# A change to a kernel

A Trainium2 kernel in Tile. Each change is traced through the code before it is run; then its result is given, and at the end why.

## The inputs

From the reference program:

~~~python
D_MODEL = 1024
BATCH = 1
SEQ = 512
DEPTH = 1
D_MIX = D_MODEL
D_ATTN = D_MIX // 2
D_SSM = D_MIX - D_ATTN
ATTN_HEADS = 4
ATTN_QK_DIM = D_ATTN // (2 * ATTN_HEADS)
ATTN_V_DIM = D_ATTN // ATTN_HEADS
SSM_GROUP_WIDTH = 16
SSM_GROUPS = D_SSM // SSM_GROUP_WIDTH
SSM_STATE = 64
D_IN_PROJ = 3 * D_ATTN + D_SSM
N_EXPERTS = 32
TOP_K = 4
D_FF = D_MODEL
SWIGLU_LIMIT = 7.0
SWIGLU_ALPHA = 1.702
Q_BLOCK = 128
MOE_BLOCK = 128
RMS_EPS = 1e-6
DT_MIN = 1e-3
DT_MAX = 1e-1
MASK_VALUE = -1e30
kernel_name = 'hybrid_diffattn_s5_moe_block'
~~~

The reference program's inputs, by name, type and shape:

~~~text
x: float32 [1, 512, 1024]
c: float32 [1, 1024]
w_ada: float32 [1, 1024, 6144]
b_ada: float32 [1, 6144]
norm1_g: float32 [1, 1024]
w_in: float32 [1, 1024, 2048]
lq1: float32 [1, 64]
lk1: float32 [1, 64]
lq2: float32 [1, 64]
lk2: float32 [1, 64]
subln_g: float32 [1, 128]
ssm_a_re: float32 [1, 32, 64]
ssm_a_im: float32 [1, 32, 64]
ssm_log_dt: float32 [1, 32]
ssm_b_re: float32 [1, 32, 64, 16]
ssm_b_im: float32 [1, 32, 64, 16]
ssm_c_re: float32 [1, 32, 16, 64]
ssm_c_im: float32 [1, 32, 16, 64]
ssm_d: float32 [1, 512]
w_glu: float32 [1, 512, 512]
b_glu: float32 [1, 512]
w_out: float32 [1, 1024, 1024]
norm2_g: float32 [1, 1024]
w_router: float32 [1, 1024, 32]
b_router: float32 [1, 32]
w1: float32 [1, 32, 1024, 2048]
b1: float32 [1, 32, 2048]
w2: float32 [1, 32, 1024, 1024]
b2: float32 [1, 32, 1024]
final_g: float32 [1024]
~~~

## The kernel

This version passes the check below. Parts that the changes do not touch are left out, as marked.

~~~python
import math
from contextlib import ExitStack
import concourse.bass as bass
import concourse.tile as tile
from concourse import mybir
from concourse._compat import with_exitstack
F32 = mybir.dt.float32
F32R = mybir.dt.float32r
BF16 = mybir.dt.bfloat16
I32 = mybir.dt.int32
U32 = mybir.dt.uint32
AF = mybir.ActivationFunctionType
OP = mybir.AluOpType
AX = mybir.AxisListType
DRAM = bass.MemoryType.DRAM
PSUM = bass.MemoryType.PSUM
P = 128
D = 1024
KT = 8
S = 512
NT = 4
H = 4
G = 32
GP = 16
CW = 16
T = 8
J = 64
NE = 32
FF = 1024
EPS = 1e-6
# ... lines 31 to 36 stand in the diff
TWO_PI = 2.0 * math.pi
PI_A = 6.28125
PI_B = float.fromhex('0x1.fb5p-10')
PI_C = TWO_PI - PI_A - PI_B
@with_exitstack
def decoder_block_kernel(ctx: ExitStack, tc: tile.TileContext, A, out, dbg=None, stop=99):
    nc = tc.nc
    V, ACT, PE, POOL, SP = nc.vector, nc.scalar, nc.tensor, nc.gpsimd, nc.sync
    def dump(name, ap):
        if dbg is not None and name in dbg:
            SP.dma_start(dbg[name], ap)
    cst = ctx.enter_context(tc.tile_pool(name="cst", bufs=1))
    ring = ctx.enter_context(tc.tile_pool(name="ring", bufs=1))
    drm = ctx.enter_context(tc.tile_pool(name="drm", bufs=1, space=DRAM))
    def raw_tile():
        return ring.tile([P, 2048], F32, name="raw", tag="raw", bufs=4)
    ident = cst.tile([P, P], F32, name="ident")
    ones = cst.tile([P, P], F32, name="ones")
    V.memset(ones, 1.0)
    h2_d = drm.tile([S, D], F32, name="h2_d")
    x1_d = drm.tile([S, D], F32, name="x1_d")
    mod_d = drm.tile([4, D], F32, name="mod_d")
    pre_ctx = ExitStack()
    pre = pre_ctx.enter_context(tc.tile_pool(name="pre", bufs=1))
    pp = pre_ctx.enter_context(tc.tile_pool(name="pp", bufs=1, space=PSUM))
# ... lines 62 to 71 left out
    def t4(*shape):
        return pre.tile([P] + list(shape or (D,)), F32, name="t4", tag="T4", bufs=3)
    def tt(o, a, b, op):
        V.tensor_tensor(o, a, b, op=op)
    def small(name):
        return pre.tile([P, GP], F32, name=name)
    def cmul(orr, oi, ar, ai, br, bi, t1):
        tt(t1, ai, bi, OP.mult)
        tt(orr, ar, br, OP.mult)
        tt(orr, orr, t1, OP.subtract)
# ... lines 82 to 84 left out
    jp = pre.tile([P, P], I32, name="jp", tag="T2", bufs=4)
    POOL.iota(jp, pattern=[[1, P]], base=0, channel_multiplier=-1)
    V.tensor_scalar(ident, jp, 0.0, None, op0=OP.is_equal)
# ... lines 88 to 125 left out
    ACT.activation(cs, c_col, AF.Tanh, scale=0.5)
    V.scalar_tensor_tensor(cs, cs, 1.0, c_col, op0=OP.add, op1=OP.mult)
    V.tensor_scalar(cs, cs, 0.5, None, op0=OP.mult)
    V.tensor_scalar(bsc, bsc, 1.0, None, op0=OP.add)
# ... lines 130 to 134 left out
    are, aim, bglu_col, sub_col = col2[:, 0:16], col2[:, 16:32], col2[:, 32:36], col2[:, 36:37]
    hbg = pre.tile([P, 4], F32, name="hbg")
    V.tensor_scalar(hbg, bglu_col, 0.5, None, op0=OP.mult)
# ... lines 138 to 151 left out
    sq = t4()
    for t in range(NT):
        ACT.activation(sq, xts[t], AF.Square, accum_out=ss[:, t:t + 1])
    V.tensor_scalar(ss, ss, 1.0 / D, EPS, op0=OP.mult, op1=OP.add)
    POOL.tensor_tensor(rstd, ss, mhalf, op=OP.pow)
# ... lines 157 to 159 left out
    def proj_weights(c0, permute=False):
# ... lines 161 to 163 left out
        wh, wl = hl_tile("A"), hl_tile("B" if permute else "A")
# ... lines 165 to 177 left out
    def proj_T(weights, evac):
        wh, wl = weights
        for f in range(2):
            ps = ps_mm()
# ... lines 182 to 191 left out
    def modulation(kp):
        ks = slice(2 * kp, 2 * kp + 2)
        pm = ps_mm()
# ... lines 195 to 214 left out
    def features(kp):
        hf2 = t4(2, 512)
        for k in (2 * kp, 2 * kp + 1):
# ... lines 218 to 224 left out
            for f in range(4):
                fs_ = slice((f % 2) * P, (f % 2 + 1) * P)
# ... lines 227 to 241 left out
    V.tensor_scalar(kk, kk, RND, None, op0=OP.subtract)
# ... lines 243 to 248 left out
    ACT.activation(ch, th, AF.Sin, scale=0.5)
# ... lines 250 to 295 left out
    def outer(dst, x, part, sign, q4, pw):
# ... lines 297 to 299 left out
        pb = (lambda z: pw[:, z].rearrange("p t g -> p g t")[:, gs, :, None].to_broadcast(sh))
# ... lines 301 to 314 left out
    FT = [hl_tile("B", F32) for _ in range(2)]
# ... lines 316 to 333 left out
    for i, n in enumerate(('ssm_c_re', 'ssm_c_im')):
# ... lines 335 to 337 left out
        pc = ps_tp()
# ... lines 339 to 367 left out
    V.tensor_reduce(ls, lp, axis=AX.X, op=OP.add)
# ... lines 369 to 371 left out
    V.tensor_scalar(lam1, lam1, LAMBDA_INIT, None, op0=OP.add)
# ... lines 373 to 376 left out
    sx = hl_tile("B", F32).rearrange("p (z g j) -> p z g j", z=2, j=J)
# ... lines 378 to 407 left out
        acc2 = hl_tile("A", F32) if b2 else pre.tile([P, 2048], F32, name="acc2", tag="xt", bufs=2)
# ... lines 409 to 422 left out
    def mod_rows(b2, acc2):
        for i in range(2):
            for n in range(2):
                ps = ps_mm()
# ... lines 427 to 434 left out
    def proj_v(half):
        wh, wl = proj_weights(1024 + 256 * half)
        for t in range(NT):
            ps = ps_mm()
            ts = slice(t * P, (t + 1) * P)
# ... lines 440 to 450 left out
    EE = [hl_tile("B", F32) for _ in range(2)]
# ... lines 452 to 454 left out
    M = [hl_tile("B", F32) for _ in range(2)]
# ... lines 456 to 461 left out
    for q4 in range(4):
# ... lines 463 to 467 left out
        ps = ps_sa()
# ... lines 469 to 490 left out
    mask = cst.tile([P, NT, NE], BF16, name="mask")
    Gt = cst.tile([P, NT, NE], F32, name="Gt")
    wo = A['w_out'][0].rearrange("(k p) n -> p k n", p=P)
    WOH, WOL = [], []
    def out_weights():
        for kp2 in range(4):
# ... lines 497 to 504 left out
            wh, wl = hl_tile("A"), hl_tile("B")
# ... lines 506 to 509 left out
    def attend(i, h, pr):
# ... lines 511 to 514 left out
        for m in range(2):
            sl = slice(64 * m, 64 * (m + 1))
            ps = ps_sa()
# ... lines 518 to 520 left out
            ACT.activation(pr[:, m, 0:nk], ps[:, 0:nk], AF.Exp, bias=mx[:, m:m + 1],
                           accum_out=sm2[:, m:m + 1])
# ... lines 523 to 530 left out
        aT = t2()
        ACT.activation(aT[:, 0:nk], pt[:, 0:nk], AF.Copy)
        return aT
    def attend_tile(i):
        pav = ps_sa()
        for h in range(H):
            if h % 2 == 0:
                pr2 = hl_tile("A", F32) if i < 2 else pre.tile([P, 2048], F32, name="pr", tag="xt", bufs=2)
                pr2 = pr2.rearrange("p (h m q) -> p h m q", h=2, m=2)
            aT = attend(i, h, pr2[:, h % 2])
# ... lines 541 to 546 left out
        for h in range(H):
            ACT.activation(o[:, h * P:(h + 1) * P], pav[:, h * P:(h + 1) * P], AF.Square,
                           accum_out=so[:, h:h + 1])
        V.tensor_scalar(so, so, 1.0 / P, EPS, op0=OP.mult, op1=OP.add)
        POOL.tensor_tensor(ro, so, mhalf, op=OP.pow)
# ... lines 552 to 561 left out
    def out_tile(t):
        ts = slice(t * P, (t + 1) * P)
# ... lines 564 to 567 left out
        pss = [ps_sa(), ps_sa()] if t % 2 else [ps_mm(), ps_mm()]
        for k in [4, 5, 6, 7, 0, 1, 2, 3]:
            wh, wl = WOH[k // 2][:, k % 2], WOL[k // 2][:, k % 2]
            for n in range(2):
                ns = slice(n * 512, (n + 1) * 512)
                PE.matmul(pss[n], mh[:, k, ts], wh[:, ns], start=(k == 4), stop=False)
                PE.matmul(pss[n], mh[:, k, ts], wl[:, ns], start=False, stop=False)
            for n in range(2):
                ns = slice(n * 512, (n + 1) * 512)
                PE.matmul(pss[n], ml[:, k, ts], wh[:, ns], start=False, stop=(k == 3))
        s2 = pre.tile([P, 2], F32, name="s2", tag="s2", bufs=2)
        for n in range(2):
            ns = slice(n * 512, (n + 1) * 512)
# ... lines 581 to 589 left out
        V.tensor_tensor(h2, h2, sh2, op=OP.add)
# ... lines 591 to 597 left out
        pg = ps_tp()
# ... lines 599 to 605 left out
        V.tensor_scalar(lg[:, 1], lg[:, 0], m8[:, 3:4], 0.0, op0=OP.is_gt, op1=OP.add,
                        accum_out=m8[:, 8:9])
# ... lines 608 to 615 left out
        V.scalar_tensor_tensor(lg[:, 4], lg[:, 4], 1.0, lg[:, 1], op0=OP.mult, op1=OP.mult,
                               accum_out=m8[:, 10:11])
# ... lines 618 to 620 left out
    def y_block(q4):
        ys = t4(512).rearrange("p (i a j) -> p i a j", a=2, j=J)
        for a in range(2):
            ps = ps_mm()
# ... lines 625 to 640 left out
    for k in range(4):
        SP.dma_start(wg_[:, 512 * k:512 * k + 512],
                     A['w_glu'][0, k * P:(k + 1) * P].rearrange("(g c) n -> c g n", c=CW))
    wg = hl_tile("A", F32)
    ACT.activation(wg.rearrange("p (k c g) -> p k g c", g=8, c=CW),
                   wg_.rearrange("p (k g c) -> p k g c", g=8, c=CW), AF.Copy)
    wg = wg.rearrange("p (k n) -> p k n", n=512)
    ms = [mod_sums(0)]
# ... lines 649 to 651 left out
    mod_rows(0, ms[0])
    ms.append(mod_sums(1))
    attend_tile(1)
    zt = pre.tile([P, 4, 512], F32, name="zt", tag="T8", bufs=1)
    for f in range(4):
        SP.dma_start(zt[:, f].rearrange("p (t j) -> p t j", t=T), y_d[f].rearrange("t f j -> f t j"))
    for f in range(2):
        ACT.activation(zt[:, 2 * f:2 * f + 2], zt[:, 2 * f:2 * f + 2], AF.Gelu_apprx_tanh)
    for f in range(4):
        ps = ps_mm()
        for k in range(4):
            PE.matmul(ps, wg[:, k, f * P:(f + 1) * P], zt[:, k], start=(k == 0), stop=(k == 3))
        sg = t4(512)
        ACT.activation(sg, ps, AF.Tanh, bias=hbg[:, f:f + 1], scale=0.5)
        V.tensor_scalar(sg, sg, 0.5, 0.5, op0=OP.mult, op1=OP.add)
        V.tensor_tensor(sg, sg, zt[:, f], op=OP.mult)
        sv = sg.rearrange("p (t j) -> p t j", t=T)
        ov = mh[:, 4 + f].rearrange("p (j t) -> p t j", t=T)
        ACT.activation(ov, sv, AF.Copy)
        V.tensor_tensor(ml[:, 4 + f].rearrange("p (j t) -> p t j", t=T), sv, ov.bitcast(F32),
                        op=OP.subtract)
    attend_tile(2)
    mod_rows(1, ms[1])
# ... lines 675 to 677 left out
    SP.dma_start(g1b, mod_d[0:1].to_broadcast([P, D]))
    rows = pre.tile([P, 2, D], F32, name="rows", tag="T8", bufs=1)
    gs2, sh2 = rows[:, 0], rows[:, 1]
    SP.dma_start(sh2, mod_d[1:2].to_broadcast([P, D]))
    SP.dma_start(gs2, A['norm2_g'].to_broadcast([P, D]))
    sc2 = t4()
    SP.dma_start(sc2, mod_d[2:3].to_broadcast([P, D]))
    V.scalar_tensor_tensor(gs2, sc2, 1.0, gs2, op0=OP.add, op1=OP.mult)
    for t in range(NT):
        out_tile(t)
    dump('G', Gt)
    pre_ctx.close()
    if stop <= 4:
        if dbg is not None:
            with tc.tile_pool(name="dd", bufs=1) as dd:
                for nme, dt_ in (('x1', x1_d), ('h2', h2_d)):
                    z = dd.tile([P, NT, D], F32, name="z" + nme)
# ... lines 695 to 793 stand in the diff
        return mo.tile([P, 2048], F32, name="raw2", tag="raw2", bufs=NRAW - 4)
    def w1_chunk(eidx, half, kp2):
        w = weight_tile()
        for i in range(2):
            SP.dma_start(w[:, i * D:(i + 1) * D].rearrange("p (u n) -> p u n", u=2),
                         w1v[eidx, :, 2 * kp2 + i, :, half * 512:(half + 1) * 512])
        return w
    def w2_chunk(eidx, kp2):
        w = weight_tile()
# ... lines 803 to 815 stand in the diff
        for t in range(NT):
# ... lines 817 to 842 stand in the diff
            xT = mo.tile([P, KT, 64], F32, name="xTl", tag="xTl", bufs=2)
            B.aT = mo.tile([P, KT, 64], F32, name="aTl", tag="aTl", bufs=2)
            pt = ps_m()
            for k in range(KT):
                PE.transpose(pt[:, k * 64:(k + 1) * 64], xg[0:64, k * P:(k + 1) * P], ident[0:64, 0:64])
            ACT.activation(xT, pt.rearrange("p (k q) -> p k q", q=64), AF.Copy)
        else:
            xT = mo.tile([P, 2, KT, P], F32R, name="xT", tag="xT", bufs=1)
            B.aT = mo.tile([P, 2, KT, P], F32R, name="aT", tag="aT", bufs=1)
            for hf in range(2):
                pt = ps_m()
                for k in range(4):
                    kk_ = 4 * hf + k
                    PE.transpose(pt[:, k * P:(k + 1) * P], xg[:, kk_ * P:(kk_ + 1) * P], ident)
                pv4 = pt.rearrange("p (k q) -> p k q", q=P)
                ks = slice(4 * hf, 4 * hf + 4)
                ACT.activation(xT[:, 0, ks], pv4, AF.Copy)
                V.tensor_tensor(xT[:, 1, ks], pv4, xT[:, 0, ks].bitcast(F32), op=OP.subtract)
        B.xT = xT
        return B
    selrow = {}
    for light in (False, True):
        sr_ = mo.tile([P, P], F32, name="selrow%d" % light)
        V.memset(sr_, 1.0)
        if light:
            V.memset(sr_[0:64, 64:128], 0.0)
            V.memset(sr_[64:128, 0:64], 0.0)
        selrow[light] = sr_
    def up_step(B, half, k, w, wh, wl, pss, first, last):
        hs = slice(half * 512, (half + 1) * 512)
        if B.light:
            if first:
                PE.matmul(pss[0], B.sel, b1t[:, hs], start=True, stop=False)
            for u in range(2):
                PE.matmul(pss[0][64 * u:64 * u + 64], B.xT[:, k], w[:, u * 512:(u + 1) * 512],
                          start=False, stop=last)
            return
        if first:
            for u in range(2):
                us = slice(64 * u, 64 * u + 64)
                PE.matmul(pss[u], B.sel[us], b1t[us, hs], start=True, stop=False)
        xh = B.xT[:, 0, k]
        for u in range(2):
            PE.matmul(pss[u], xh, wh[:, u * 512:(u + 1) * 512], start=False, stop=False)
            PE.matmul(pss[u], xh, wl[:, u * 512:(u + 1) * 512], start=False, stop=False)
        for u in range(2):
            PE.matmul(pss[u], B.xT[:, 1, k], wh[:, u * 512:(u + 1) * 512], start=False, stop=last)
    def act_half(B, half, pss):
        fs = slice(4 * half, 4 * half + 4)
        if B.light:
            gu = mo.tile([P, 512], F32, name="gu", tag="gu", bufs=1)
            ACT.activation(gu, pss[0], AF.Copy)
            pt = ps_m()
            for k in range(4):
                PE.transpose(pt[:, k * P:(k + 1) * P], gu[:, k * P:(k + 1) * P], ident)
            p4 = pt.rearrange("p (k u q) -> p u k q", u=2, q=64)
            gate_p, up_p = p4[:, 0], p4[:, 1]
            gm, um = (mo.tile([P, 512], F32, name=z, tag="am", bufs=4)[:, 0:256].rearrange("p (k q) -> p k q", q=64)
                      for z in ("gm", "um"))
            res = B.aT[:, fs]
        else:
            gate_p, up_p = pss
            gm = mo.tile([P, 512], F32, name="gm", tag="am", bufs=4)
            um = mo.tile([P, 512], F32, name="um", tag="am", bufs=4)
            res = um
        V.tensor_scalar(gm, gate_p, SWIGLU_LIMIT, None, op0=OP.min)
        V.tensor_scalar(um, up_p, SWIGLU_LIMIT, -SWIGLU_LIMIT, op0=OP.min, op1=OP.max)
        ACT.activation(gm, gm, AF.Gelu_apprx_sigmoid)
        V.scalar_tensor_tensor(res, um, 1.0, gm, op0=OP.add, op1=OP.mult)
        if not B.light:
            pt = ps_m()
            for k in range(4):
                PE.transpose(pt[:, k * P:(k + 1) * P], um[:, k * P:(k + 1) * P], ident)
            u4 = pt.rearrange("p (k q) -> p k q", q=P)
            hi, lo = B.aT[:, 0, fs, :], B.aT[:, 1, fs, :]
            ACT.activation(hi, u4, AF.Copy)
            V.tensor_tensor(lo, u4, hi.bitcast(F32), op=OP.subtract)
    def down_step(B, k, w, wh, wl, pss, first, last):
        if B.light:
            for n in range(2):
                PE.matmul(pss[0][64 * n:64 * n + 64], B.aT[:, k], w[:, n * 512:(n + 1) * 512],
                          start=first, stop=last)
            return
        for n in range(2):
            ns = slice(n * 512, (n + 1) * 512)
            PE.matmul(pss[n], B.aT[:, 0, k], wh[:, ns], start=first, stop=False)
            PE.matmul(pss[n], B.aT[:, 0, k], wl[:, ns], start=False, stop=False)
# ... lines 930 to 969 stand in the diff
                wk = [z[:, i * D:(i + 1) * D] for z in ws] + [None] * (3 - len(ws))
                for B, p2 in zip(blocks, pss):
                    if half == 2:
                        down_step(B, k, *wk, p2, k == 0, k == KT - 1)
                    else:
                        up_step(B, half, k, *wk, p2, k == 0, k == KT - 1)
            if kp2 == 3 and half < 2:
                acts[c + 1] = (half, pss)
            for f in hooks.get(c, ()):
                f()
            if c in acts:
                for B, p2 in zip(blocks, acts[c][1]):
                    act_half(B, acts[c][0], p2)
            if c == 11:
                for B, p2 in zip(blocks, pss):
                    gated(B, p2)
            yield
# ... lines 987 to 1021 stand in the diff
                continue
# ... lines 1023 to 1112 stand in the diff
        'b2', 'final_g']
def kernel(**inputs):
    import numpy as np
    import concourse.bacc as bacc
    from concourse.bass_utils import run_bass_kernel_spmd
    nc = bacc.Bacc("TRN2", target_bir_lowering=False, num_devices=1)
    arrays, aps = {}, {}
    for name in _INS:
        a = np.ascontiguousarray(inputs[name])
        arrays[f"in_{name}_dram"] = a
        aps[name] = nc.dram_tensor(f"in_{name}_dram", a.shape, mybir.dt.from_np(a.dtype),
                                   kind="ExternalInput").ap()
    out = nc.dram_tensor("out_0_dram", (1, S, D), F32, kind="ExternalOutput").ap()
    with tile.TileContext(nc) as tc:
# ... lines 1127 to 1129 left out
~~~

## The check

Each version is built for the chip and then run in the instruction-level simulator with its race detector on. The run must end, and the outputs must be finite and agree with the reference within bounds. A version can fail by a data race, a semaphore race, a deadlock, NaN or inf, wrong values, a read of memory that it has not written, or a refusal by the build. The simulator fills memory that was never written with NaN and refuses most reads of bytes that still belong to an earlier tile. Tile gives a tile its slot at its first write; tiles of one tag take their slots in the order in which the code first writes them, while other ready work may be reordered; a deadlock over slots is found when the kernel is built.

## Change 1, to the kernel above

~~~diff
--- before.py
+++ after.py
@@ -31,6 +31,7 @@
 SWIGLU_LIMIT = 7.0
 NHEAVY = 15
 LEAD = 6
+CUT = 9
 NRAW = 7
 LAMBDA_INIT = 0.8 - 0.6 * math.exp(-0.3 * 0)
 RND = 12582912.0
@@ -695,99 +696,42 @@
                     SP.dma_start(z, dt_.rearrange("(t p) d -> p t d", p=P))
                     dump(nme, z)
         return
-    mo = ctx.enter_context(tc.tile_pool(name="mo", bufs=1))
-    mp = ctx.enter_context(tc.tile_pool(name="mp", bufs=1, space=PSUM))
+    mo = ctx.enter_context(tc.tile_pool(name="mo", bufs=1, reuse_waits="tile"))
+    mp = ctx.enter_context(tc.tile_pool(name="mp", bufs=1, space=PSUM, reuse_waits="tile"))
     def ps_g():
         return mp.tile([P, 512], F32, name="pg", tag="pg", bufs=6)
     def ps_m():
         return mp.tile([P, 512], F32, name="pm", tag="pm", bufs=2)
     acc = mo.tile([P, NT, D], F32, name="acc")
-    wi = mo.tile([P, 896], I32, name="wi", tag="xg", bufs=2)
-    POOL.iota(wi, pattern=[[1, 896]], base=-384, channel_multiplier=-1)
-    tri = mo.tile([P, 896], BF16, name="tri", tag="xT", bufs=1)
+    wi = mo.tile([P, 256], I32, name="wi", tag="aT", bufs=1)
+    POOL.iota(wi, pattern=[[1, 256]], base=0, channel_multiplier=-1)
+    tri = mo.tile([P, 256], BF16, name="tri", tag="xT", bufs=1)
     V.tensor_scalar(tri, wi, 0.0, None, op0=OP.is_ge)
     iot = mo.tile([P, 512], F32, name="iot")
     POOL.iota(iot, pattern=[[1, 512]], base=0, channel_multiplier=0, allow_small_or_imprecise_dtypes=True)
-    io2 = mo.tile([P, P], F32, name="io2")
-    V.tensor_copy(io2[:, 0:64], iot[:, 0:64])
-    V.tensor_copy(io2[:, 64:128], iot[:, 0:64])
+    slots = mo.tile([P, 3, P], F32, name="slots")
+    io1, io2, io128 = slots[:, 0], slots[:, 1], slots[:, 2]
+    V.tensor_scalar(io1, iot[:, 0:P], 1.0, None, op0=OP.add)
+    for i in range(2):
+        V.tensor_scalar(io2[:, 64 * i:64 * i + 64], iot[:, 0:64], 1.0, None, op0=OP.add)
+        V.tensor_scalar(io128[:, 64 * i:64 * i + 64], iot[:, 0:64], 129.0, None, op0=OP.add)
     pcol = mo.tile([P, NT], F32, name="pcol")
     POOL.iota(pcol, pattern=[[P, NT]], base=0, channel_multiplier=1, allow_small_or_imprecise_dtypes=True)
     ecol = mo.tile([P, 2], F32, name="ecol")
     for i in range(4):
         V.tensor_scalar(ecol[32 * i:32 * i + 32, 0:1], pcol[32 * i:32 * i + 32, 0:1], -32.0 * i, None, op0=OP.add)
-    inc = mo.tile([P, 513], F32, name="inc", tag="am", bufs=4)
-    V.memset(inc[:, 0:1], 0.0)
-    mask4 = mo.tile([P, NT, 4, NE], BF16, name="mask4", tag="am", bufs=4)
-    for t in range(NT):
-        V.tensor_copy(mask4[:, t], mask[:, t, None].to_broadcast([P, 4, NE]))
-    pn = ps_m()
-    for t in range(NT):
-        PE.matmul(pn, mask4[:, t].rearrange("p a e -> p (a e)"), tri[:, 384 - P * t:896 - P * t],
-                  start=(t == 0), stop=(t == NT - 1))
-    V.tensor_copy(inc[:, 1:513], pn)
-    posT = mo.tile([P, 512], F32, name="posT", tag="am", bufs=4)
-    V.tensor_tensor(posT, inc[:, 1:513], inc[:, 0:512], op=OP.subtract)
-    V.tensor_tensor(posT, posT, inc[:, 1:513], op=OP.mult)
-    V.tensor_scalar(posT, posT, -1.0, None, op0=OP.add)
-    V.tensor_copy(ecol[:, 1:2], inc[:, 512:513])
-    key = mo.tile([P, 4], F32, name="key")
-    V.tensor_scalar(key[:, 0:1], ecol[:, 1:2], 32.0, 32.0, op0=OP.mult, op1=OP.add)
-    V.tensor_tensor(key[:, 0:1], key[:, 0:1], ecol[:, 0:1], op=OP.subtract)
-    V.tensor_scalar(key[:, 1:2], ecol[:, 0:1], 0.0, None, op0=OP.is_gt)
-    V.tensor_tensor(key[:, 0:1], key[:, 0:1], key[:, 1:2], op=OP.mult)
-    pk = ps_m()
-    PE.transpose(pk[:, 0:P], key[:, 0:1].to_broadcast([P, P]), ident)
-    gtm = mo.tile([P, NE], F32, name="gtm")
-    V.tensor_scalar(gtm, pk[:, 0:NE], key[:, 0:1], 0.0, op0=OP.is_gt, op1=OP.add,
-                    accum_out=key[:, 2:3])
-    perm = mo.tile([P, NE], F32, name="perm")
-    V.tensor_scalar(perm, iot[:, 0:NE], key[:, 2:3], None, op0=OP.is_equal)
-    po = ps_m()
-    for i in range(2):
-        PE.matmul(po[0:1, i * NE:(i + 1) * NE], ecol[0:32, i:i + 1], perm[0:32], start=True, stop=True)
-    orow = mo.tile([1, 2, NE], F32, name="orow")
-    V.tensor_copy(orow, po[0:1, 0:64])
-    ordi = mo.tile([1, NE], I32, name="ordi")
-    V.tensor_copy(ordi, orow[:, 0])
-    GT = mo.tile([32, 512], F32, name="GT", tag="am", bufs=4)
-    pgt = ps_m()
-    for t in range(NT):
-        PE.transpose(pgt[0:32, t * P:(t + 1) * P], Gt[:, t], ident)
-    V.tensor_copy(GT, pgt[0:32])
-    pr_ = ps_m()
-    for t in range(NT):
-        ts = slice(t * P, (t + 1) * P)
-        PE.matmul(pr_[:, t * NE:(t + 1) * NE], posT[0:32, ts], perm[0:32], start=True, stop=True)
-        PE.matmul(pr_[:, 128 + t * NE:128 + (t + 1) * NE], GT[:, ts], perm[0:32], start=True, stop=True)
-    posr = mo.tile([P, NT, NE], F32, name="posr")
-    V.tensor_copy(posr, pr_[:, 0:128].rearrange("p (t e) -> p t e", t=NT))
-    tb = mo.tile([P, NT, 66], F32R, name="tb")
-    pgr = pr_[:, 128:256].rearrange("p (t e) -> p t e", t=NT)
-    ACT.activation(tb[:, :, 0:32], pgr, AF.Copy)
-    V.tensor_tensor(tb[:, :, 32:64], pgr, tb[:, :, 0:32].bitcast(F32), op=OP.subtract)
-    V.tensor_copy(tb[:, :, 64:66], pcol[:, :, None].to_broadcast([P, NT, 2]))
-    b1r = raw_tile()
-    for u in range(2):
-        for a in range(2):
-            o = 64 * u + 32 * a
-            SP.dma_start(b1r[o:o + 32, 0:D], A['b1'][0, :, u * D:(u + 1) * D])
-    b1t = mo.tile([P, D], F32R, name="b1t")
-    ACT.activation(b1t, b1r[:, 0:D], AF.Copy)
-    for u in range(2):
-        o = 64 * u + 32
-        V.tensor_tensor(b1t[o:o + 32], b1r[o:o + 32, 0:D], b1t[o:o + 32].bitcast(F32), op=OP.subtract)
-    b2r = raw_tile()
-    SP.dma_start(b2r[0:32, 0:D], A['b2'][0])
-    for t in range(NT):
-        for n in range(2):
-            ps = ps_g()
-            PE.matmul(ps, GT[:, t * P:(t + 1) * P], b2r[0:32, n * 512:(n + 1) * 512], start=True, stop=True)
-            ACT.activation(acc[:, t, n * 512:(n + 1) * 512], ps, AF.Copy)
+    is0 = mo.tile([P, 1], F32, name="is0")
+    V.tensor_scalar(is0, ecol[:, 0:1], 0.0, None, op0=OP.is_equal)
+    tb0 = mo.tile([P, NT, 4], F32R, name="tb0")
+    ACT.activation(tb0[:, :, 0:1], Gt[:, :, 0:1], AF.Copy)
+    V.tensor_tensor(tb0[:, :, 1:2], Gt[:, :, 0:1], tb0[:, :, 0:1].bitcast(F32), op=OP.subtract)
+    V.tensor_copy(tb0[:, :, 2:4], pcol[:, :, None].to_broadcast([P, NT, 2]))
     w1v = A['w1'][0].rearrange("e (k p) (u n) -> e p k u n", p=P, u=2)
     w2v = A['w2'][0].rearrange("e (k p) n -> e p k n", p=P)
     turn = [0]
     def weight_tile():
+        if turn[0] < 0:
+            return mo.tile([P, 2048], F32, name="hA", tag="hA", bufs=3)
         turn[0] += 1
         if (turn[0] - 1) % NRAW < 4:
             return raw_tile()
@@ -803,13 +747,13 @@
         SP.dma_start(w.rearrange("p (k n) -> p k n", n=D), w2v[eidx, :, 2 * kp2:2 * kp2 + 2, :])
         return w
     def split(w):
-        wh, wl = (mo.tile([P, 2048], F32R, name="h" + t, tag="h" + t, bufs=n) for t, n in (("A", 3), ("B", 3)))
+        wh, wl = (mo.tile([P, 2048], F32R, name="h" + t, tag="h" + t, bufs=n) for t, n in (("A", 3), ("B", 2)))
         ACT.activation(wh, w, AF.Copy)
         V.tensor_tensor(wl, w, wh.bitcast(F32), op=OP.subtract)
         return wh, wl
     class Block:
         pass
-    def prepare(light, posc, ghi, selc, pat):
+    def prepare(light, posc, ghi, selc, pat, tab, width):
         B = Block()
         B.light = light
         oh = mo.tile([P, NT, P], F32R, name="oh", tag="oh", bufs=1)
@@ -817,26 +761,26 @@
             V.tensor_scalar(oh[:, t], pat, posc(t), None, op0=OP.is_equal)
         pm = ps_m()
         for t in range(NT):
-            PE.matmul(pm[:, 0:66], oh[:, t], tb[:, t], start=(t == 0), stop=(t == NT - 1))
-        meta = mo.tile([P, 4], F32, name="meta", tag="meta", bufs=4)
+            PE.matmul(pm[:, 0:width], oh[:, t], tab[:, t], start=(t == 0), stop=(t == NT - 1))
+        z = "l" if light else "h"
+        meta = mo.tile([P, 4], F32, name="meta", tag="meta" + z, bufs=3)
         ms = mo.tile([P, 66], F32, name="ms", tag="ms", bufs=2)
-        V.tensor_copy(ms, pm[:, 0:66])
+        V.tensor_copy(ms[:, 0:width], pm[:, 0:width])
         tid = mo.tile([P, 1], U32, name="tid", tag="tid", bufs=2)
-        V.tensor_copy(tid, ms[:, 64:65])
-        B.gate = meta[:, 0:1]
-        ghi(ms, B.gate)
-        oT = mo.tile([P, 512], F32R, name="oT", tag="oT", bufs=4)
-        V.tensor_scalar(oT, iot, ms[:, 64:65], None, op0=OP.is_equal)
-        B.oT = oT
+        V.tensor_copy(tid, ms[:, width - 2:width - 1])
         n = 64 if light else P
         xg = mo.tile([P, D], F32, name="xg", tag="xg", bufs=2)
         POOL.indirect_dma_start(out=xg[0:n], out_offset=None, in_=h2_d[:, :],
                                 in_offset=bass.IndirectOffsetOnAxis(ap=tid[0:n, :1], axis=0))
+        B.gate = meta[:, 0:1]
+        ghi(ms, B.gate)
+        B.oT = mo.tile([P, 512], F32R, name="oT", tag="oT" + z, bufs=2)
+        V.tensor_scalar(B.oT, iot, ms[:, width - 2:width - 1], None, op0=OP.is_equal)
         B.xg, B.n, B.selc = xg, n, selc
         return B
     def prepare2(B):
         light, xg, n, selc = B.light, B.xg, B.n, B.selc
-        sel = mo.tile([P, P], F32R, name="sel", tag="sel", bufs=2)
+        sel = mo.tile([P, P], F32R, name="sel", tag="sel%d" % light, bufs=2)
         V.tensor_scalar(sel, selrow[light], selc, None, op0=OP.mult)
         B.sel = sel
         if light:
@@ -930,40 +874,145 @@
         for n in range(2):
             ns = slice(n * 512, (n + 1) * 512)
             PE.matmul(pss[n], B.aT[:, 1, k], wh[:, ns], start=False, stop=last)
+    mask4 = mo.tile([P, NT, 4, NE], BF16, name="mask4", tag="am", bufs=4)
+    for t in range(NT):
+        ACT.activation(mask4[:, t], mask[:, t, None].to_broadcast([P, 4, NE]), AF.Copy)
+    pc = ps_m()
+    for t in range(NT):
+        for z in range(t + 1):
+            PE.matmul(pc[:, t * NE:(t + 1) * NE], tri[:, 0:128] if z == t else tri[:, 128:256], mask[:, z],
+                      start=(z == 0), stop=(z == t))
+    pt_ = ps_m()
+    for t in range(NT):
+        PE.matmul(pt_[:, 0:2], mask4[:, t].rearrange("p a e -> p (a e)"), tri[:, 128:130],
+                  start=(t == 0), stop=(t == NT - 1))
+    pg2 = mo.tile([P, NT, 2, NE], F32, name="pg2")
+    V.tensor_tensor(pg2[:, :, 0], pc[:, 0:128].rearrange("p (t e) -> p t e", t=NT), mask, op=OP.mult)
+    def first_gate(ms, g):
+        V.tensor_tensor(g, ms[:, 0:1], ms[:, 1:2], op=OP.add)
+    first = prepare(False, lambda t: pg2[:, t, 0, 0:1], first_gate, is0, io1, tb0, 4)
+    V.tensor_copy(ecol[:, 1:2], pt_[:, 0:1])
+    key = mo.tile([P, 4], F32, name="key")
+    V.tensor_scalar(key[:, 0:1], ecol[:, 1:2], 32.0, 32.0, op0=OP.mult, op1=OP.add)
+    V.tensor_tensor(key[:, 0:1], key[:, 0:1], ecol[:, 0:1], op=OP.subtract)
+    V.tensor_scalar(key[:, 1:2], ecol[:, 0:1], 0.0, None, op0=OP.is_gt)
+    V.tensor_tensor(key[:, 0:1], key[:, 0:1], key[:, 1:2], op=OP.mult)
+    pk = ps_m()
+    PE.transpose(pk[:, 0:P], key[:, 0:1].to_broadcast([P, P]), ident)
+    gtm = mo.tile([P, NE], F32, name="gtm")
+    V.tensor_scalar(gtm, pk[:, 0:NE], key[:, 0:1], 0.0, op0=OP.is_gt, op1=OP.add,
+                    accum_out=key[:, 2:3])
+    perm2 = mo.tile([P, 2, NE], F32, name="perm2")
+    V.memset(perm2[0:64], 0.0)
+    perm = mo.tile([P, NE], F32, name="perm")
+    V.tensor_scalar(perm, iot[:, 0:NE], key[:, 2:3], None, op0=OP.is_equal)
+    po = ps_m()
+    for i in range(2):
+        PE.matmul(po[0:1, i * NE:(i + 1) * NE], ecol[0:32, i:i + 1], perm[0:32], start=True, stop=True)
+    orow = mo.tile([1, 2, NE], F32, name="orow")
+    V.tensor_copy(orow, po[0:1, 0:64])
+    ordi = mo.tile([1, NE], I32, name="ordi")
+    V.tensor_copy(ordi, orow[:, 0])
+    for i in range(2):
+        V.tensor_copy(perm2[32 * i:32 * i + 32, i], perm[32 * i:32 * i + 32])
+    ACT.activation(pg2[:, :, 1], Gt, AF.Copy)
+    pgt = ps_m()
+    for t in range(NT):
+        PE.transpose(pgt[0:64, t * P:(t + 1) * P], pg2[:, t].rearrange("p a e -> p (a e)"), ident)
+    pgT = mo.tile([64, 512], F32, name="pgT", tag="am", bufs=4)
+    ACT.activation(pgT, pgt[0:64], AF.Copy)
+    pr_ = ps_m()
+    for t in range(NT):
+        PE.matmul(pr_[:, t * 64:(t + 1) * 64], pgT[:, t * P:(t + 1) * P],
+                  perm2[0:64].rearrange("p a e -> p (a e)"), start=True, stop=True)
+    prv = pr_[:, 0:256].rearrange("p (t a e) -> p a t e", t=NT, a=2)
+    posr = mo.tile([P, NT, NE], F32, name="posr")
+    V.tensor_copy(posr, prv[:, 0])
+    tb = mo.tile([P, NT, 66], F32R, name="tb")
+    ACT.activation(tb[:, :, 0:32], prv[:, 1], AF.Copy)
+    V.tensor_tensor(tb[:, :, 32:64], prv[:, 1], tb[:, :, 0:32].bitcast(F32), op=OP.subtract)
+    V.tensor_copy(tb[:, :, 64:66], pcol[:, :, None].to_broadcast([P, NT, 2]))
+    prepare2(first)
+    def gates_by_expert():
+        GT = mo.tile([32, 512], F32, name="GT", tag="am", bufs=4)
+        pgt = ps_m()
+        for t in range(NT):
+            PE.transpose(pgt[0:32, t * P:(t + 1) * P], Gt[:, t], ident)
+        V.tensor_copy(GT, pgt[0:32])
+        return GT
+    b1r = mo.tile([P, D], F32, name="b1r", tag="yy", bufs=1)
+    for u in range(2):
+        for a in range(2):
+            o = 64 * u + 32 * a
+            POOL.dma_start(b1r[o:o + 32], A['b1'][0, :, u * D:(u + 1) * D])
+    b1t = mo.tile([P, D], F32R, name="b1t")
+    ACT.activation(b1t, b1r, AF.Copy)
+    for u in range(2):
+        o = 64 * u + 32
+        V.tensor_tensor(b1t[o:o + 32], b1r[o:o + 32], b1t[o:o + 32].bitcast(F32), op=OP.subtract)
     pend = []
+    g2b = mo.tile([P, D], F32, name="g2b")
+    g2l = mo.tile([P, 512], F32, name="g2l")
+    def late_loads():
+        SP.dma_start(g2b, mod_d[3:4].to_broadcast([P, D]))
+        for n in range(2):
+            SP.dma_start(g2l[64 * n:64 * n + 64], mod_d[3:4, n * 512:(n + 1) * 512].to_broadcast([64, 512]))
+        SP.dma_start(acc, x1_d.rearrange("(t p) d -> p t d", p=P))
+    def down_bias(n):
+        ns = slice(n * 512, (n + 1) * 512)
+        b2r = mo.tile([32, 512], F32, name="b2r", tag="am", bufs=4)
+        SP.dma_start(b2r, A['b2'][0, :, ns])
+        V.tensor_tensor(b2r, b2r, g2b[0:32, ns], op=OP.mult)
+        GT = gates_by_expert()
+        for t in range(NT):
+            ps = ps_m()
+            PE.matmul(ps, GT[:, t * P:(t + 1) * P], b2r, start=True, stop=True)
+            V.tensor_tensor(acc[:, t, ns], acc[:, t, ns], ps, op=OP.add)
     def gated(B, pss):
+        def rows(ps, g, hi, lo):
+            gy = mo.tile([P, 512], F32, name="gy", tag="am", bufs=4)
+            V.scalar_tensor_tensor(gy, ps, B.gate, g, op0=OP.mult, op1=OP.mult)
+            ACT.activation(hi, gy, AF.Copy)
+            V.tensor_tensor(lo, gy, hi.bitcast(F32), op=OP.subtract)
         if B.light:
             yy = mo.tile([P, 2, 512], F32R, name="yyl", tag="yyl", bufs=2)
-            ACT.activation(yy[:, 0], pss[0], AF.Copy, scale=B.gate)
-            V.scalar_tensor_tensor(yy[:, 1], pss[0], B.gate, yy[:, 0].bitcast(F32), op0=OP.mult, op1=OP.subtract)
-            parts = [[(B.oT[64 * n:64 * n + 64], yy[64 * n:64 * n + 64, z]) for z in range(2)] for n in range(2)]
+            rows(pss[0], g2l, yy[:, 0], yy[:, 1])
         else:
             yy = mo.tile([P, 2, D], F32R, name="yy", tag="yy", bufs=1)
             for n in range(2):
                 ns = slice(n * 512, (n + 1) * 512)
-                ACT.activation(yy[:, 0, ns], pss[n], AF.Copy, scale=B.gate)
-                V.scalar_tensor_tensor(yy[:, 1, ns], pss[n], B.gate, yy[:, 0, ns].bitcast(F32),
-                                       op0=OP.mult, op1=OP.subtract)
-            parts = [[(B.oT, yy[:, z, n * 512:(n + 1) * 512]) for z in range(2)] for n in range(2)]
-        pend.append(parts)
+                rows(pss[n], g2b[:, ns], yy[:, 0, ns], yy[:, 1, ns])
+        pend.append((B, yy))
     def scatter(t):
+        ps = [ps_m(), ps_m()]
+        ts = slice(t * P, (t + 1) * P)
+        mms = [(n, B.oT[:, ts], yy[:, z, n * 512:(n + 1) * 512])
+               for B, yy in pend if not B.light for n in range(2) for z in range(2)]
+        mms += [(n, B.oT[64 * n:64 * n + 64, ts], yy[64 * n:64 * n + 64, z])
+                for B, yy in pend if B.light for z in range(2) for n in range(2)]
+        seen = [0, 0]
+        for n, oT, rows in mms:
+            seen[n] += 1
+            PE.matmul(ps[n], oT, rows, start=(seen[n] == 1), stop=(2 * seen[n] == len(mms)))
         for n in range(2):
-            ps = ps_m()
-            mms = [m for parts in pend for m in parts[n]]
-            for i, (oT, yy) in enumerate(mms):
-                PE.matmul(ps, oT[:, t * P:(t + 1) * P], yy, start=(i == 0), stop=(i == len(mms) - 1))
             ns = slice(n * 512, (n + 1) * 512)
-            V.tensor_tensor(acc[:, t, ns], acc[:, t, ns], ps, op=OP.add)
+            V.tensor_tensor(acc[:, t, ns], acc[:, t, ns], ps[n], op=OP.add)
         if t == NT - 1:
             pend.clear()
-    def expert(eidx, blocks, hooks):
-        acts = {}
+    def expert(eidx, blocks, hooks, cut=None):
+        acts, ahead = {}, {}
+        def load(c):
+            half, kp2 = divmod(c, 4)
+            return w2_chunk(eidx, kp2) if half == 2 else w1_chunk(eidx, half, kp2)
         heavy = any(not B.light for B in blocks)
         for c in range(12):
             half, kp2 = divmod(c, 4)
             if kp2 == 0:
                 pss = [[ps_g()] if B.light else [ps_g(), ps_g()] for B in blocks]
-            w = w2_chunk(eidx, kp2) if half == 2 else w1_chunk(eidx, half, kp2)
+            if cut and c == cut[0]:
+                ahead = {z: load(z) for z in range(c, 12)}
+                cut[1]()
+            w = ahead[c] if c in ahead else load(c)
             ws = [w] + (list(split(w)) if heavy else [])
             for i in range(2):
                 k = 2 * kp2 + i
@@ -987,35 +1036,106 @@
     def rank_block(r, light, pat):
         def ghi(ms, g):
             V.tensor_tensor(g, ms[:, r:r + 1], ms[:, 32 + r:33 + r], op=OP.add)
-        return prepare(light, lambda t: posr[:, t, r:r + 1], ghi, perm[:, r:r + 1], pat)
-    io128 = mo.tile([P, P], F32, name="io128")
-    V.tensor_scalar(io128, io2, 128.0, None, op0=OP.add)
+        return prepare(light, lambda t: posr[:, t, r:r + 1], ghi, perm[:, r:r + 1], pat, tb, 66)
     def rank_blocks(r):
-        light = r != 31 and r >= NHEAVY
-        bl = [rank_block(r, light, io2 if light else iot[:, 0:P])]
+        light = r >= NHEAVY
+        bl = [rank_block(r, light, io2 if light else io1)]
         if r == 0:
             bl.append(rank_block(r, True, io128))
         return bl
-    def stream(ranks, first):
-        ready = first
+    ov = {}
+    def beyond_tables():
+        caps = mo.tile([1, 2, NE], F32, name="caps")
+        V.memset(caps[:, 0], 64.0)
+        V.memset(caps[:, 0, 0:NHEAVY], 128.0)
+        V.memset(caps[:, 0, 31:32], 128.0)
+        V.memset(caps[:, 0, 0:1], 192.0)
+        V.tensor_tensor(caps[:, 1], orow[:, 1], caps[:, 0], op=OP.subtract)
+        orw = mo.tile([1, 4, NE], F32, name="orw")
+        V.tensor_scalar(orw[:, 3], caps[:, 1], 0.0, None, op0=OP.is_gt)
+        for i in (128.0, 256.0, 384.0):
+            V.scalar_tensor_tensor(orw[:, 3], caps[:, 1], i, orw[:, 3], op0=OP.is_gt, op1=OP.add)
+        V.tensor_tensor_scan(orw[:, 0], ones[0:1, 0:NE], orw[:, 3], 0.0, op0=OP.mult, op1=OP.add)
+        V.tensor_tensor(orw[:, 1], orw[:, 0], orw[:, 3], op=OP.subtract)
+        V.scalar_tensor_tensor(orw[:, 1], orw[:, 1], -128.0, caps[:, 0], op0=OP.mult, op1=OP.add)
+        V.tensor_copy(orw[:, 2], orow[:, 0])
+        nblk = mo.tile([1, 1], I32, name="nblk")
+        V.tensor_copy(nblk, orw[:, 0, NE - 1:NE])
+        pb = ps_m()
+        PE.matmul(pb[:, 0:96], ones[0:1, :], orw[:, 0:3].rearrange("o a r -> o (a r)"), start=True, stop=True)
+        cmpm = mo.tile([P, NE], F32, name="cmpm")
+        blk = mo.tile([P, 3], F32, name="blk")
+        V.tensor_scalar(cmpm, pb[:, 0:32], pcol[:, 0:1], 0.0, op0=OP.is_le, op1=OP.add, accum_out=blk[:, 0:1])
+        V.tensor_scalar(cmpm, iot[:, 0:NE], blk[:, 0:1], None, op0=OP.is_equal)
+        cm2 = mo.tile([P, NE], F32, name="cm2")
+        for z in range(2):
+            V.scalar_tensor_tensor(cm2, pb[:, 32 + 32 * z:64 + 32 * z], 1.0, cmpm, op0=OP.mult, op1=OP.mult,
+                                   accum_out=blk[:, 1 + z:2 + z])
+        V.scalar_tensor_tensor(blk[:, 1:2], pcol[:, 0:1], 128.0, blk[:, 1:2], op0=OP.mult, op1=OP.add)
+        tab = mo.tile([P, 3, NE], F32, name="tab")
+        pt_ = ps_m()
+        for z in range(3):
+            PE.transpose(pt_[:, z * P:(z + 1) * P], blk[:, z:z + 1].to_broadcast([P, P]), ident)
+        V.tensor_copy(tab, pt_[:, 0:384].rearrange("p (z b) -> p z b", z=3)[:, :, 0:NE])
+        eblk = mo.tile([1, NE], I32, name="eblk")
+        V.tensor_copy(eblk, tab[0:1, 2])
+        ov.update(nblk=nblk, eblk=eblk, tab=tab)
+    def beyond():
+        while pend:
+            if not todo:
+                todo.extend(range(NT))
+            scatter(todo.pop(0))
+        nblk, eblk, tab = ov['nblk'], ov['eblk'], ov['tab']
+        turn[0] -= 1 << 20
+        nb = nc.values_load(nblk[0:1, 0:1], min_val=0, max_val=NE)
+        with tc.For_i(0, nb, 1) as it:
+            eo = SP.value_load(eblk[0:1, bass.ds(it, 1)], min_val=0, max_val=NE - 1)
+            cur = mo.tile([P, 2], F32, name="cur")
+            V.tensor_copy(cur, tab[:, 0:2, bass.ds(it, 1)].rearrange("p z o -> p (z o)"))
+            ohr = mo.tile([P, NE], F32, name="ohr")
+            V.tensor_scalar(ohr, iot[:, 0:NE], cur[:, 0:1], None, op0=OP.is_equal)
+            pc4 = mo.tile([P, NT, NE], F32, name="pc4", tag="am", bufs=4)
+            V.tensor_tensor(pc4, posr, ohr[:, None].to_broadcast([P, NT, NE]), op=OP.mult)
+            pcs = mo.tile([P, NT], F32, name="pcs")
+            V.tensor_reduce(pcs, pc4, axis=AX.X, op=OP.add)
+            V.tensor_scalar(pcs, pcs, cur[:, 1:2], None, op0=OP.subtract)
+            pe64 = mo.tile([P, NE + 1], F32, name="pe64")
+            V.scalar_tensor_tensor(pe64[:, 0:NE], perm, 1.0, ohr, op0=OP.mult, op1=OP.mult,
+                                   accum_out=pe64[:, NE:NE + 1])
+            def gdyn(ms, g):
+                mm2 = mo.tile([P, 3, NE], F32, name="mm2")
+                for z in range(2):
+                    V.tensor_tensor(mm2[:, z], ms[:, 32 * z:32 * z + 32], ohr, op=OP.mult)
+                V.scalar_tensor_tensor(mm2[:, 2], mm2[:, 0], 1.0, mm2[:, 1], op0=OP.mult, op1=OP.add, accum_out=g)
+            bo = prepare(False, lambda t: pcs[:, t:t + 1], gdyn, pe64[:, NE:NE + 1], io1, tb, 66)
+            prepare2(bo)
+            for _ in expert(eo, [bo], {}):
+                pass
+            for t in range(NT):
+                scatter(t)
+        turn[0] += 1 << 20
+    def stream(ranks, ready, cut=None):
         for n, r in enumerate(ranks):
             e = 0 if r == 31 else SP.value_load(ordi[0:1, r:r + 1], min_val=0, max_val=NE - 1)
-            hooks, nxt = {}, []
-            if n + 1 < len(ranks):
+            hooks, nxt, last = {}, [], n + 1 == len(ranks)
+            if not last:
                 hooks[6] = [lambda: nxt.extend(rank_blocks(ranks[n + 1]))]
                 hooks[10] = [lambda: [prepare2(B) for B in nxt]]
-            yield from expert(e, ready, hooks)
+            yield from expert(e, ready, hooks, cut if last else None)
             ready = nxt
-    ranks = [[31] + list(range(1, 8)) + [0] + list(range(8, NHEAVY)), list(range(30, NHEAVY - 1, -1))]
-    firsts = [rank_blocks(r[0]) for r in ranks]
-    for bl in firsts:
-        for B in bl:
-            prepare2(B)
-    streams = [stream(r, f) for r, f in zip(ranks, firsts)]
+    todo = []
+    heavy = stream([31] + list(range(1, 8)) + [0] + list(range(8, NHEAVY)), [first])
     for _ in range(LEAD):
-        next(streams[0])
-    todo = []
+        next(heavy)
+    ready = rank_blocks(30)
+    for B in ready:
+        prepare2(B)
+    light = stream(list(range(30, NHEAVY - 1, -1)), ready, (CUT, beyond))
+    streams = [heavy, light]
+    later = [late_loads, lambda: down_bias(0), lambda: down_bias(1), beyond_tables]
+    step = 0
     while streams:
+        step += 1
         for s in list(streams):
             if next(s, 0) == 0:
                 streams.remove(s)
@@ -1023,90 +1143,25 @@
             if todo:
                 scatter(todo.pop(0))
             elif len(pend) > 1:
-                todo = list(range(NT))
-    for t in todo or range(NT):
-        scatter(t)
-    caps = mo.tile([1, 2, NE], F32, name="caps")
-    V.memset(caps[:, 0], 64.0)
-    V.memset(caps[:, 0, 0:NHEAVY], 128.0)
-    V.memset(caps[:, 0, 31:32], 128.0)
-    V.memset(caps[:, 0, 0:1], 192.0)
-    V.tensor_tensor(caps[:, 1], orow[:, 1], caps[:, 0], op=OP.subtract)
-    orw = mo.tile([1, 4, NE], F32, name="orw")
-    V.tensor_scalar(orw[:, 3], caps[:, 1], 0.0, None, op0=OP.is_gt)
-    for i in (128.0, 256.0, 384.0):
-        V.scalar_tensor_tensor(orw[:, 3], caps[:, 1], i, orw[:, 3], op0=OP.is_gt, op1=OP.add)
-    V.tensor_tensor_scan(orw[:, 0], ones[0:1, 0:NE], orw[:, 3], 0.0, op0=OP.mult, op1=OP.add)
-    V.tensor_tensor(orw[:, 1], orw[:, 0], orw[:, 3], op=OP.subtract)
-    V.scalar_tensor_tensor(orw[:, 1], orw[:, 1], -128.0, caps[:, 0], op0=OP.mult, op1=OP.add)
-    V.tensor_copy(orw[:, 2], orow[:, 0])
-    nblk = mo.tile([1, 1], I32, name="nblk")
-    V.tensor_copy(nblk, orw[:, 0, NE - 1:NE])
-    pb = ps_m()
-    PE.matmul(pb[:, 0:96], ones[0:1, :], orw[:, 0:3].rearrange("o a r -> o (a r)"), start=True, stop=True)
-    cmpm = mo.tile([P, NE], F32, name="cmpm")
-    blk = mo.tile([P, 3], F32, name="blk")
-    V.tensor_scalar(cmpm, pb[:, 0:32], pcol[:, 0:1], 0.0, op0=OP.is_le, op1=OP.add, accum_out=blk[:, 0:1])
-    V.tensor_scalar(cmpm, iot[:, 0:NE], blk[:, 0:1], None, op0=OP.is_equal)
-    cm2 = mo.tile([P, NE], F32, name="cm2")
-    for z in range(2):
-        V.scalar_tensor_tensor(cm2, pb[:, 32 + 32 * z:64 + 32 * z], 1.0, cmpm, op0=OP.mult, op1=OP.mult,
-                               accum_out=blk[:, 1 + z:2 + z])
-    V.scalar_tensor_tensor(blk[:, 1:2], pcol[:, 0:1], 128.0, blk[:, 1:2], op0=OP.mult, op1=OP.add)
-    tab = mo.tile([P, 3, NE], F32, name="tab")
-    pt_ = ps_m()
-    for z in range(3):
-        PE.transpose(pt_[:, z * P:(z + 1) * P], blk[:, z:z + 1].to_broadcast([P, P]), ident)
-    V.tensor_copy(tab, pt_[:, 0:384].rearrange("p (z b) -> p z b", z=3)[:, :, 0:NE])
-    eblk = mo.tile([1, NE], I32, name="eblk")
-    V.tensor_copy(eblk, tab[0:1, 2])
-    nb = nc.values_load(nblk[0:1, 0:1], min_val=0, max_val=NE)
-    with tc.For_i(0, nb, 1) as it:
-        eo = SP.value_load(eblk[0:1, bass.ds(it, 1)], min_val=0, max_val=NE - 1)
-        cur = mo.tile([P, 2], F32, name="cur")
-        V.tensor_copy(cur, tab[:, 0:2, bass.ds(it, 1)].rearrange("p z o -> p (z o)"))
-        ohr = mo.tile([P, NE], F32, name="ohr")
-        V.tensor_scalar(ohr, iot[:, 0:NE], cur[:, 0:1], None, op0=OP.is_equal)
-        pc4 = mo.tile([P, NT, NE], F32, name="pc4", tag="am", bufs=4)
-        V.tensor_tensor(pc4, posr, ohr[:, None].to_broadcast([P, NT, NE]), op=OP.mult)
-        pcs = mo.tile([P, NT], F32, name="pcs")
-        V.tensor_reduce(pcs, pc4, axis=AX.X, op=OP.add)
-        V.tensor_scalar(pcs, pcs, cur[:, 1:2], None, op0=OP.subtract)
-        pe64 = mo.tile([P, NE + 1], F32, name="pe64")
-        V.scalar_tensor_tensor(pe64[:, 0:NE], perm, 1.0, ohr, op0=OP.mult, op1=OP.mult,
-                               accum_out=pe64[:, NE:NE + 1])
-        def gdyn(ms, g):
-            mm2 = mo.tile([P, 3, NE], F32, name="mm2")
-            for z in range(2):
-                V.tensor_tensor(mm2[:, z], ms[:, 32 * z:32 * z + 32], ohr, op=OP.mult)
-            V.scalar_tensor_tensor(mm2[:, 2], mm2[:, 0], 1.0, mm2[:, 1], op0=OP.mult, op1=OP.add, accum_out=g)
-        bo = prepare(False, lambda t: pcs[:, t:t + 1], gdyn, pe64[:, NE:NE + 1], iot[:, 0:P])
-        prepare2(bo)
-        for _ in expert(eo, [bo], {}):
-            pass
-        for t in range(NT):
-            scatter(t)
+                todo.extend(range(NT))
+            elif later and step > (1 if len(later) == 4 else 40):
+                later.pop(0)()
     dump('acc', acc)
     if stop <= 5:
         return
-    g2b = mo.tile([P, D], F32, name="g2b", tag="gu", bufs=1)
-    SP.dma_start(g2b, mod_d[3:4].to_broadcast([P, D]))
     fgb = mo.tile([P, D], F32, name="fgb", tag="aT", bufs=1)
     SP.dma_start(fgb, bass.AP(tensor=A['final_g'].tensor, offset=A['final_g'].offset, ap=[[0, P], [1, D]]))
     nhalf = mo.tile([P, 1], F32, name="nhalf")
     V.memset(nhalf, -0.5)
     for t in range(NT):
-        ts = slice(t * P, (t + 1) * P)
-        x1 = mo.tile([P, D], F32, name="x1", tag="xg", bufs=2)
-        SP.dma_start(x1, x1_d[ts])
-        V.tensor_tensor(acc[:, t], acc[:, t], g2b, op=OP.mult)
-        V.tensor_tensor(acc[:, t], acc[:, t], x1, op=OP.add)
+        scatter(t)
+        sq = mo.tile([P, D], F32, name="sq", tag="xg", bufs=2)
         fs_ = mo.tile([P, 2], F32, name="fs", tag="fs", bufs=2)
-        ACT.activation(x1, acc[:, t], AF.Square, accum_out=fs_[:, 0:1])
+        ACT.activation(sq, acc[:, t], AF.Square, accum_out=fs_[:, 0:1])
         V.tensor_scalar(fs_[:, 0:1], fs_[:, 0:1], 1.0 / D, EPS, op0=OP.mult, op1=OP.add)
         POOL.tensor_tensor(fs_[:, 1:2], fs_[:, 0:1], nhalf, op=OP.pow)
         V.scalar_tensor_tensor(acc[:, t], acc[:, t], fs_[:, 1:2], fgb, op0=OP.mult, op1=OP.mult)
-        SP.dma_start(out[0, ts], acc[:, t])
+        SP.dma_start(out[0, t * P:(t + 1) * P], acc[:, t])
 _INS = ['x', 'c', 'w_ada', 'b_ada', 'norm1_g', 'w_in', 'lq1', 'lk1', 'lq2', 'lk2', 'subln_g',
         'ssm_a_re', 'ssm_a_im', 'ssm_log_dt', 'ssm_b_re', 'ssm_b_im', 'ssm_c_re', 'ssm_c_im',
         'ssm_d', 'w_glu', 'b_glu', 'w_out', 'norm2_g', 'w_router', 'b_router', 'w1', 'b1', 'w2',
~~~

### Trace

1. Hunks in order.
- `CUT = 9` is added.
- Both MoE pools get `reuse_waits="tile"`. `wi` and `tri` shrink to 256 columns, with tags "aT" and "xT". `io1/io2/io128` become 1-based, and `is0` and `tb0` are new. The routing tables and the b1/b2 loads move out. `weight_tile` returns tag "hA" when `turn[0] < 0`.
- `split`: "hB" goes from 3 slots to 2.
- `prepare` takes `tab, width`. "meta" (3) and "oT" (2) are split by light/heavy, and "sel" is split likewise.
- The routing is rebuilt from `pc`, `pt_` and `pg2`. `late_loads`, `down_bias`, `gated` and `scatter` are new or rewritten, and `expert` gains `ahead/cut`.
- The `For_i` moves into `beyond()`, called at chunk 9 of the last light expert. The driver gains `later`.
- The final loop scatters and drops the x1 load and the g2 multiply.

2. Positions. `wi = j - p`, so `tri[:, 0:128]` is j >= p and `tri[:, 128:256]` is all ones. `pc` block t is the inclusive count, and times `mask` it is 1..n for chosen tokens and 0 otherwise. Against `io1` = 1..128 this selects the same slots as the old 0-based pair. `io128` = 129..192 continues rank 0. In the loop `pcs` = position minus offset is in 1..128 for the block and at most 0 for unchosen tokens. The arithmetic holds.

3. Do the four groups in `pc` spoil each other? The Trainium skill, "PSUM — Partial Sum Buffer", states that a starting matmul clears the bank's written-bits but not the data, and that matmuls complete in program order. Group t ends (`stop=(z == t)`) before group t+1 starts, so finished columns keep their sums. `pr_` uses single matmuls on disjoint columns and is equally safe.

4. "pm" has two slots. `pc` takes slot 0 and `pt_` slot 1. The `pm` of `prepare` needs slot 0, freed by the `pg2` multiply written before it. `pk` needs slot 1, freed by `V.tensor_copy(ecol[:, 1:2], pt_[:, 0:1])` one line group earlier. `scatter` takes both slots, and no other "pm" tile lives across a call.

5. First reads. `ms[:, 0:4]` is written, and `first_gate` and `tid` read columns 0 to 2. `tb0` columns 0..3 are all written. `perm2[0:64]` is zeroed, then filled on its diagonal blocks. `pg2[:, :, 1]` is written before the transposes. `is0` is 1 on partitions 0, 32, 64 and 96, the four b1 hi/lo rows of expert 0. `b1r` leaves tag "yy" after the subtracts, long before the first `yy`.

6. Driver by hand. Let s be `step`. The heavy stream yields its chunk index 5+s, the light stream s-1.
- At s=1 neither `next` passes `step > 1`.
- At s=2 the heavy `next` pops `late_loads`, which writes `g2b`, `g2l` and `acc`.
- The first `gated` is heavy c=11 at s=6, after the `g2b` load.
- Heavy expert j gates at s=12j+6, light expert j at s=12j+12. At s=12 `pend` holds 2, the scatters run in s=13 and 14, and `pend` clears before s=18.
- At s=41 and 42 `todo` is empty and `pend` is empty, so both `down_bias` calls and `beyond_tables` run.
- Rank 0 (j=8) gates two blocks at s=102, which scatter by s=104. The light j=8 block stays alone from s=108 until heavy j=9 at s=114. From then on light waits for heavy.
- Light j=14 reaches c=9 at s=178. Heavy expert 14 gated at s=174, and its scatters ended at s=176.
- Heavy expert 15 is at chunk index 183, its c=3, in that same step.

7. Matmul counts in `scatter`. A heavy or light block adds two matmuls per n, so `2 * seen[n] == len(mms)` marks each group's last. The final loop scatters heavy 15 (s=186) or light 14 (s=180). The driver sees `len(pend) > 1` at s=186 and extends `todo`, then both generators end, so the final loop adds both exactly once.

8. Slots before the cut. "oTh" has 2 slots. Heavy j+1's `oT` is written at c=6 (s=12j+1) while j is live. For j up to 8, block j-1, gated at 12j-6, scatters at 12j+1 and 12j+2, written later than that `oT`. Its readers are scatter matmuls needing "pm" slots. The `oT` write sits after `V.tensor_copy(tid, ...)`, which frees `pm`, so the scheduler can hold only the `oT` write until the scatters end. This is tight but acyclic, given that other ready work may be reordered.

9. What is live when `beyond()` enters `tc.For_i` at s=178? The lists from step 6 settle it.
- Heavy expert 15 has run c=0..3. Its half-0 `pss` holds two "pg" tiles, and `acts[4]` reads them only at c=4, written after the loop.
- Light 14 is in half 2. Its `pss` was allocated at c=8 and holds one "pg" tile. Its half-1 tile was read by `act_half` at c=8.
- That makes three of six "pg" slots held. The loop's expert needs half 0 (2), then half 1 (2) at c=4 before `act_half` of half 0. The matmuls of half 1 can be held until `act_half` frees two, so "pg" alone is survivable.

10. Does "xT" survive? The tag has `bufs=1`: `xT = mo.tile([P, 2, KT, P], F32R, name="xT", tag="xT", bufs=1)`. Step 6 placed heavy 15 at c=3, which would leave readers of its `B.xT` at c=4..7 after the loop. That count needs a check against the list: `[31] + range(1, 8) + [0] + range(8, 15)` has 1+7+1+7 = 16 experts, 192 chunks. The light list `range(30, 14, -1)` has 16 ranks, 30 down to 15, not 15. Steps 6, 7 and 9 took j=14 as the last light expert, which is wrong.

11. Corrected timing. The last light expert is j=15, and its c=9 is index 189, s=190. The heavy stream gates its last expert at s=186 and is removed at s=187.
- Light 14 (s=180) and heavy 15 scatter from s=187 on. Only light `next`s remain, so t=0,1,2 run at s=187..189.
- In `beyond`, `while pend` pops t=3 and clears `pend`.
- All heavy tags ("xT", "aT", "yy", "oTh", "metah", "sel0", "hA", "hB") are then free.
- Light 15 holds one "pg" tile, "aTl", "oTl", "metal" and three `ahead` weight tiles from the raw rings. The loop uses none of the light tags and five "pg" slots remain.
- Light 15 gates at s=192, `len(pend)` is 1, and the final loop scatters it with two matmuls per n.

12. "hA" inside the loop. Each chunk takes `w` and `wh` from 3 slots. c=0 uses slots 0 and 1. The c=1 `w` takes slot 2, and its `wh` takes slot 0, freed after split 0. The c=2 `w` takes slot 1 after the c=0 matmuls. Each wait points backwards. The tag now holds F32 and F32R tiles of 8 KiB each. The Trainium skill does not say how the builder treats that mix, but `wh` is written by the scalar copy before any matmul reads it.

13. Open PSUM group. Light 15's down group starts at c=8 and resumes after the loop without `start`. Its bank is held throughout, so its bits stay set.

14. Space. New: `g2b` 4 KiB, `g2l` 2 KiB, `pg2` 1 KiB, `slots` about 0.5 KiB net, "sel" 1 KiB. Freed: one "hB" slot of 8 KiB, and "gu" shrinks by 2 KiB. The net is near zero.

15. Forecast. No certain fault remains after the correction in step 11. The possible ones rank as follows: a slot cycle at "oTh" or "oTl" (step 8), then a refusal over `reuse_waits` or the mixed "hA". The riskiest new access is the loop running inside light expert 15. It is closed by `if turn[0] < 0: return mo.tile(..., tag="hA")` and by the `while pend` drain. The version is expected to pass.

Verdict before the run: it passes the check (chance of passing: 66 in 100).

### Result

The version deadlocked.

~~~text
DeadlockException: Deadlock detected!
Tile pg_11595 (needed by I-11520, BassTileLoopBlock from kernel.py::1091) is waiting for a slot of tag 'pg' (without tag= or offset=, a tile's tag is its name) of pool 'mp' (bufs=6); only 1 of that tag's slots is held (by pg_11468), but this control-flow block can't start until as many are free as its body uses.
If the tiles on a line above must be live at the same time, raise bufs= for their tag or give some of them another tag.
  line 1181, in kernel: with tile.TileContext(nc) as tc:
~~~

## Trying a fix

The loop block I-11520 needs `pg_11595`, but of six "pg" slots one is held, by `pg_11468`. `beyond` opens `tc.For_i` at `CUT = 9` of the last light expert. Its half-2 `pss`, first written at c=8, is still accumulating there and has matmuls and `gated` to come. The loop's heavy expert calls `ps_g()` twice in each of three halves: six tiles, with five slots free. A block claims its slots before it starts, so step 9's hope that matmuls could wait inside it fails. The `expert` call with `(CUT, beyond)` set this off. The body must fit five slots. PSUM's eight banks are already taken (6 + 2), and c=8 would still hold the half-1 tile, so reusing half 0's pair for half 2 keeps the cut.

~~~diff
--- before.py
+++ after.py
@@ -1009,5 +1009,8 @@
             half, kp2 = divmod(c, 4)
             if kp2 == 0:
-                pss = [[ps_g()] if B.light else [ps_g(), ps_g()] for B in blocks]
+                if half == 2 and turn[0] < 0:
+                    pss = acts[4][1]
+                else:
+                    pss = [[ps_g()] if B.light else [ps_g(), ps_g()] for B in blocks]
             if cut and c == cut[0]:
                 ahead = {z: load(z) for z in range(c, 12)}
~~~

Only the loop has `turn[0] < 0`, so its body now makes four "pg" tiles against five free slots. `act_half` reads half 0's pair at c=4; the c=8 matmuls start afresh with `start=True`, and Tile orders them after those reads. In "am", "pm", "hA", "hB" and the heavy tags nothing appears held at the cut. The remaining risk is a fault behind this one, in the loop's space or in the light sum held across it. Chance of passing: 77 in 100.

The patched version passed the check.

The pass confirms that six "pg" tiles in the loop body, with one slot held, blocked it; four fit. It was not run on a chip. The patch cures the fault and keeps the cut; the loop's halves 0 and 2 now share banks. The try's "c=8 would still hold the half-1 tile" holds in code order only: its one reader may run ahead.

## Why change 1 failed

The rule comes from the build's message: a control-flow block cannot start until a tag such as "pg" here, whose held tile the body does not use, has as many free slots as the block's body uses (at most `bufs`). The held tile could not leave early either. It is released only by `gated`, whose `gy` has tag "am"; first writes of a tag keep code order, so `gy` follows the loop's `pc4`, `gm` and `um`. Before the change the loop stood after the last `scatter`, with no "pg" tile live.

On a chip. The build stops while the instructions are being ordered, so no program exists and nothing reaches a chip.

The trace in hindsight. Step 11 found the held tile and dismissed it: "The loop uses none of the light tags and five "pg" slots remain." It leaned on step 9, "so "pg" alone is survivable". Both assumed, unchecked, that a dynamic loop takes slots one at a time as straight code does. Step 13 noted the bank "held throughout" and checked only its bits.

Step 11 also miscounted the scatters. `todo` fills on the heavy `next` at s=186, so t=0..3 run at s=186..189 and `while pend` finds nothing at s=190. Step 15 therefore credits a drain that does nothing at this cut. Two smaller slips did no harm. In step 6, `pend` is not empty at s=42, because heavy expert 3 gates there (12*3+6), but `beyond_tables` still runs since `len(pend)` is only 1. In step 8, `pm` is freed by `V.tensor_copy(ms[:, 0:width], pm[:, 0:width])`, not by the `tid` copy, which reads `ms`. The other suspicions ("oTh", `reuse_waits`, mixed "hA") stand in the patched version and are not faults under this check.

To carry over. When a control-flow block such as `tc.For_i` is moved into the middle of other work, count for each tag the slots its body uses (one for each tile it allocates, at most `bufs`) against the slots free at entry. Where these are too few, check that the release of the tiles still held does not wait for the block, as a first write on a tag that the block writes earlier does.
